# A change to a kernel

A Trainium2 kernel in Tile for eight cores. Each change is traced through the code before it is run; then its result is given, and at the end why.

## The inputs

From the reference program:

~~~python
D_MODEL = 2048
BATCH = 1
SEQ = 256
DEPTH = 2
N_A_LAYERS = DEPTH // 2
N_B_LAYERS = DEPTH - N_A_LAYERS
MLA_HEADS = 16
Q_LORA = 512
KV_LORA = 512
QK_NOPE = 128
QK_ROPE = 64
QK_HEAD = QK_NOPE + QK_ROPE
V_HEAD = 128
MLA_WIDTH = MLA_HEADS * V_HEAD
A_IN_COLS = Q_LORA + KV_LORA + QK_ROPE + MLA_WIDTH
ROPE_THETA = 10000.0
Q_BLOCK = 128
DIL_GROUPS = ((128, 1), (512, 4), (2048, 16))
N_GROUPS = 3
DIL_HEADS = 16
DIL_HEAD_DIM = 128
DIL_WIDTH = DIL_HEADS * DIL_HEAD_DIM
B_Q_COLS = N_GROUPS * DIL_WIDTH
B_IN_COLS = B_Q_COLS + DIL_WIDTH
KV_SHARED_COLS = 2 * N_GROUPS * DIL_WIDTH
LOOKBACK = 128
BAND_BLK = 128
ALIBI_MAX = 8.0
EPS = 1e-6
NEG_INF = -1e30
kernel_name = "yoco_mla_dilated_alibi_hybrid"
_drawn_inputs = setup_float32
def setup_float32(seed: int = 0) -> dict:
    key = jax.random.key(0)
    ks = jax.random.split(key, 20)
    f32 = jnp.float32
    def w(k, shape, fan_in):
        return jax.random.normal(k, shape, f32) * (fan_in ** -0.5)
    def gain(k, shape):
        return 1.0 + 0.02 * jax.random.normal(k, shape, f32)
    nA, nB = N_A_LAYERS, N_B_LAYERS
    return {
        "x": jax.random.normal(ks[0], (BATCH, SEQ, D_MODEL), f32),
        "a_ln": gain(ks[1], (nA, D_MODEL)),
        "a_w_in": w(ks[2], (nA, D_MODEL, A_IN_COLS), D_MODEL),
        "a_ln_q": gain(ks[3], (nA, Q_LORA)),
        "a_w_q_up": w(ks[4], (nA, Q_LORA, MLA_HEADS * QK_HEAD), Q_LORA),
        "a_ln_kv": gain(ks[5], (nA, KV_LORA)),
        "a_w_kv_up": w(ks[6], (nA, KV_LORA, MLA_HEADS * (QK_NOPE + V_HEAD)), KV_LORA),
        "a_q_norm": gain(ks[7], (nA, QK_HEAD)),
        "a_k_norm": gain(ks[8], (nA, QK_HEAD)),
        "a_w_o": w(ks[9], (nA, MLA_WIDTH, D_MODEL), MLA_WIDTH),
        "kv_ln": gain(ks[10], (D_MODEL,)),
        "kv_w": w(ks[11], (D_MODEL, KV_SHARED_COLS), D_MODEL),
        "kv_k_norm": gain(ks[12], (N_GROUPS, DIL_HEAD_DIM)),
        "b_ln": gain(ks[13], (nB, D_MODEL)),
        "b_w_in": w(ks[14], (nB, D_MODEL, B_IN_COLS), D_MODEL),
        "b_q_norm": gain(ks[15], (nB, N_GROUPS, DIL_HEAD_DIM)),
        "b_w_o": w(ks[16], (nB, DIL_WIDTH, D_MODEL), DIL_WIDTH),
    }
def setup_float32(seed=0):
    import zlib
    import numpy as np
    out = dict(_drawn_inputs(seed))
    spreads = {}
    factors = {'a_ln': 8.0,
     'a_ln_q': 8.0,
     'a_ln_kv': 8.0,
     'a_q_norm': 8.0,
     'a_k_norm': 8.0,
     'kv_ln': 8.0,
     'kv_k_norm': 8.0,
     'b_ln': 8.0,
     'b_q_norm': 8.0}
    for name, (base, spread) in spreads.items():
        noise = np.random.default_rng([zlib.crc32(name.encode()), seed]).standard_normal(out[name].shape)
        drawn = base * np.exp(spread * noise) if base else spread * noise
        out[name] = __import__('jax').numpy.asarray(drawn.astype(out[name].dtype))
    for name, factor in factors.items():
        out[name] = (out[name] * factor).astype(out[name].dtype)
    return out
def setup_inputs():
    return {k: jnp.asarray(v).astype(jnp.bfloat16) for k, v in setup_float32(0).items()}
~~~

## The kernel

This version passes the check below. Parts that the changes do not touch are left out, as marked.

~~~python
import math
import ml_dtypes
import numpy as np
import concourse.bass as bass
from concourse import mybir
F32 = mybir.dt.float32
F16 = mybir.dt.float16
BF = mybir.dt.bfloat16
ACT = mybir.ActivationFunctionType
ALU = mybir.AluOpType
AX = mybir.AxisListType.X
GROUPS = [list(range(8))]
EPS = 1e-6
NB = 2
KT = 16
DILS = (1, 4, 16)
NEG = -1e30
DEPTH = 4
def input_shard_spec():
    return {}
def _tables():
    p = np.arange(128)
    ident = np.eye(128, dtype=np.float32)
    half = 32
# ... lines 25 to 34 left out
    mask_a = np.where(rel >= 0, 0.0, NEG).astype(np.float32)
    slopes = 2.0 ** (-8.0 * np.arange(1, 17, dtype=np.float32) / 16.0)
    valid = [(rel >= 0) & (rel % d == 0) & (rel // d <= 128) for d in DILS]
    bias = np.empty((8, 128, 2, 3, 256), np.float32)
# ... lines 39 to 44 left out
def kernel(tc, ins, outs):
    nc = tc.nc
    out = outs[0]
    V, S, T, G = nc.vector, nc.scalar, nc.tensor, nc.gpsimd
# ... lines 49 to 53 left out
    with ExitStack() as es:
        wp = es.enter_context(tc.sbuf_pool(name="weights", bufs=1))
        ap = es.enter_context(tc.sbuf_pool(name="acts", bufs=1))
        sp = es.enter_context(tc.sbuf_pool(name="small", bufs=2))
# ... lines 58 to 60 left out
        po = es.enter_context(tc.psum_pool(name="ps_o", bufs=1))
# ... lines 62 to 65 left out
        def A(shape, dt, name):
            return ap.tile(shape, dt, name=name)
        def W(shape, name, tag=None):
            return wp.tile(shape, BF, name=name, tag=tag or name)
        def tiny(n, name, dt=F32):
            return sp.tile([128, n], dt, name=name, tag=name)
        payc = [A([128, 258], BF, f"payc{b}") for b in range(NB)]
        evc = [A([128, 8, 258], BF, f"evc{b}") for b in range(NB)]
        payo = [A([128, 2, 128], F16, f"payo{b}") for b in range(NB)]
# ... lines 75 to 81 left out
        payg = [A([128, 2, 128], F16, f"payg{b}") for b in range(NB)]
# ... lines 83 to 89 left out
        def gather(ev, pay):
            sem = next(sem_it)
            inc = cc.remote_dma_broadcast_einops(ev, pay, remote_sem=sem, repeat="R p f -> S p R f")
            cc.wait_inc(sem, inc, acquire=[ev])
# ... lines 94 to 99 left out
        mask_a = cb[:, 128:384]
        xt = ap.tile([128, NB, 2048], BF, name="xt", tag="xt")
        w_in = ins["a_w_in"][0].rearrange("(k p) c -> p k c", p=128)
        wc = W([128, KT, 128], "wc", "wc")
        wkv = W([128, 4, 512], "wkv")
# ... lines 105 to 107 left out
        def ldx(b, h):
            nc.sync.dma_start(out=xt[:, b, 1024 * h:1024 * h + 1024], in_=x_d[b * 128:(b + 1) * 128, 1024 * h:1024 * h + 1024])
# ... lines 110 to 112 left out
        def ldv(nm, row, n):
            v_d = ins[nm]
            src = v_d[:, :] if nm == "kv_k_norm" else (v_d[0] if len(v_d.shape) > 1 else v_d[:])
            if len(src.shape) == 1:
                src = src.rearrange("(k p) -> k p", p=128)
            nc.sync.dma_start(out=vec[row:row + n, :], in_=src)
# ... lines 119 to 131 left out
        def ld(dst, src):
            i = nc.sync.dma_start(out=dst, in_=src)
            if len(chain) >= DEPTH:
                tc.add_manual_dep(i.ins, chain[-DEPTH].ins.name,
                                  mybir.DependencyInfo(mybir.DependencyClass.Sync, mybir.DependencyReason.DATA))
            chain.append(i)
        wp_ = W([128, KT, 64], "wp_")
        wg = W([128, KT, 256], "wg", "wg")
# ... lines 140 to 155 left out
        sl = bass.ds(pid * 256, 256)
        def load_b(dst, src):
            for q in range(4):
                ks = slice(4 * q, 4 * q + 4)
                ld(dst[:, ks], src[:, ks])
# ... lines 161 to 172 left out
        V.tensor_copy(id32[:], idb)
        id16 = A([128, 128], F16, "id16")
        V.tensor_copy(id16[:], idb)
        id16q = A([128, 128], F16, "id16q")
        V.tensor_scalar(out=id16q[:], in0=idb, scalar1=0.25, scalar2=None, op0=ALU.mult)
        ones = A([128, 1], BF, "ones")
        V.memset(ones[:], 1.0)
# ... lines 180 to 184 left out
        def rsqrt(dst, src, bias=0.0):
            t = sp.tile([128, 8], F32, name="lnt", tag="lnt")
            n = src.shape[-1]
            S.activation(t[:, 0:n], src, ACT.Ln, bias=bias)
            S.activation(dst, t[:, 0:n], ACT.Exp, scale=-0.5)
        def silu_pre(gps, r, tag):
            nr = tiny(1, "nr")
            V.tensor_scalar(out=nr[:], in0=r, scalar1=-1.0, scalar2=None, op0=ALU.mult)
            e = sp.tile([128, 256], F32, name="sil_e", tag="sil_e", bufs=1)
            S.activation(e[:], gps, ACT.Exp, scale=nr[:])
            V.tensor_scalar(out=e[:], in0=e[:], scalar1=1.0, scalar2=1e18, op0=ALU.add, op1=ALU.min)
            S.activation(e[:], e[:], ACT.Ln)
            S.activation(e[:], e[:], ACT.Exp, scale=-1.0)
            sg = sp.tile([128, 256], F16, name="sil_g", tag="sil_g")
            V.scalar_tensor_tensor(out=sg[:], in0=gps, scalar=r, in1=e[:], op0=ALU.mult, op1=ALU.mult)
            return sg
        def silu_T(sg, dst):
            ps = pt.tile([128, 2, 128], F16, name="sil_p", tag="tp")
            for j in range(2):
                T.transpose(ps[:, j, :], sg[:, 128 * j:128 * j + 128], id16[:])
            S.copy(dst, ps[:])
        xT = ap.tile([128, KT, 256], BF, name="xT", tag="xT")
        wch = W([128, KT, 128], "wch", "wch")
        wcl = W([128, KT, 128], "wcl", "wcl")
        wph = W([128, KT, 64], "wph", "wc")
        wg16 = wg[:].bitcast(F16)
        zt = sp.tile([128, 768], F32, name="zt", tag="sbuf_s")
        zb = zt[:, 0:256].bitcast(BF)
        V.memset(zb, 0.0)
        sgA = A([128, NB, 2, 128], F16, "sgA")
        krope = A([128, NB, 64], F32, "krope")
        khi = A([128, 3, 256], BF, "khi")
        klo = A([128, 3, 256], BF, "klo")
        vA = A([128, NB, 2, 128], F16, "vA")
        xsT = A([128, 2, 256], F32, "xsT")
        e1s, rxs, ixs, spes, rxq = [], [], [], [], []
        for b in range(NB):
            e1s.append(A([128, 1], F32, f"e1_{b}"))
            rxs.append(A([128, 1], F32, f"rx_{b}"))
            ixs.append(A([128, 1], F32, f"ix_{b}"))
            rxq.append(A([128, 1], F32, f"rxq_{b}"))
            spes.append(A([128, 1], F32, f"spe_{b}"))
        def ropef(dst, src, b, nh):
            c = rope_c[b].unsqueeze(1).to_broadcast([128, nh, 64])
            s0 = rope_s[b][:, 0:32].unsqueeze(1).to_broadcast([128, nh, 32])
            s1 = rope_s[b][:, 32:64].unsqueeze(1).to_broadcast([128, nh, 32])
            t1 = sp.tile([128, 2, 64], F32, name="rp1", tag="rp1")
            t2 = sp.tile([128, 2, 64], F32, name="rp2", tag="rp2")
            V.tensor_tensor(out=t1[:, 0:nh, :], in0=src, in1=c, op=ALU.mult)
            V.tensor_tensor(out=t2[:, 0:nh, 0:32], in0=src[:, :, 32:64], in1=s0, op=ALU.mult)
            V.tensor_tensor(out=t2[:, 0:nh, 32:64], in0=src[:, :, 0:32], in1=s1, op=ALU.mult)
            V.tensor_tensor(out=dst, in0=t1[:, 0:nh, :], in1=t2[:, 0:nh, :], op=ALU.add)
        def warm(n, z):
            wz = pm.tile([128, 512], F32, name="warm", tag="mm")
            for i in range(n):
                T.matmul(wz[:], z[:, 0:128], z, start=True, stop=True)
        gst = {}
        KORD = list(range(2, KT)) + [0, 1]
        KORD2 = list(range(4, KT)) + [2, 3, 0, 1]
        def split_wc():
            for k in (0, 1):
                pr = sp.tile([128, 128], F32, name="wcp", tag="kn", bufs=2)
# ... lines 247 to 251 left out
            for k in KORD2[:-2]:
                if k > 3:
                    S.activation(wch[:, k, :], wc[:, k, :], ACT.Copy, scale=gT[:, k:k + 1])
                V.scalar_tensor_tensor(out=wcl[:, k, :], in0=wc[:, k, :], scalar=gT[:, k:k + 1],
                                       in1=wch[:, k, :], op0=ALU.mult, op1=ALU.subtract)
        def split_wp():
            prs = []
            for h in range(2):
                ks = slice(8 * h, 8 * h + 8)
                pr = sp.tile([128, 768], F32, name="wpr", tag="sbuf_s")
                pv_ = pr[:, 0:512].rearrange("p (k c) -> p k c", k=8)
                V.tensor_tensor(out=pv_, in0=wp_[:, ks, :], in1=gT[:, ks].unsqueeze(2).to_broadcast([128, 8, 64]), op=ALU.mult)
                prs.append(pv_)
            for h in range(2):
                ks = slice(8 * h, 8 * h + 8)
                S.copy(wph[:, ks, :], prs[h])
            for h in range(2):
                ks = slice(8 * h, 8 * h + 8)
                V.tensor_tensor(out=wp_[:, ks, :], in0=prs[h], in1=wph[:, ks, :], op=ALU.subtract)
        def split_wg(eng):
            for k in range(KT):
                if eng == "pool" and k % 8 >= 3:
                    G.tensor_scalar(out=wg16[:, k, :], in0=wg[:, k, :], scalar1=gT[:, k:k + 1], scalar2=1.0, op0=ALU.mult, op1=ALU.mult)
                if eng == "dve" and k % 8 < 3:
                    V.tensor_scalar(out=wg16[:, k, :], in0=wg[:, k, :], scalar1=gT[:, k:k + 1], scalar2=None, op0=ALU.mult)
        def vec_A():
            pv = po.tile([128, 16], BF, name="pvA", tag="o")
            T.transpose(pv[:], vecA[:], cb[0:16, 0:16])
            V.tensor_copy(gT[:, 0:16], pv[:])
        def vec_rest():
            pv = po.tile([128, 46], BF, name="pv", tag="o")
            T.transpose(pv[:], vec[:], cb[0:46, 0:46])
            V.tensor_copy(gT[:, 16:62], pv[:])
            nc.gpsimd.tensor_copy(lnc[:], gT[:, bass.ds(pidp + 48, 1)])
            nc.gpsimd.tensor_copy(gown[:, 0, :], gT[:, bass.ds(pidp * 2 + 16, 2)])
            nc.gpsimd.tensor_copy(gown[:, 1, :], gT[:, bass.ds(pidp * 2 + 32, 2)])
        def x_T(b, qs=range(4)):
            tk = slice(128 * b, 128 * b + 128)
            for q in qs:
                ps = pt.tile([128, 4, 128], BF, name="xps", tag="tp")
                for i in range(4):
                    k = 4 * q + i
                    T.transpose(ps[:, i, :], xt[:, b, 128 * k:128 * k + 128], idb)
                if q % 2:
                    V.tensor_copy(xT[:, 4 * q:4 * q + 4, tk], ps[:])
                else:
                    S.copy(xT[:, 4 * q:4 * q + 4, tk], ps[:])
        def a_stage1(b):
            tk = slice(128 * b, 128 * b + 128)
            cps = pm.tile([128, 128], F32, name="cps", tag="mm")
            for k in KORD:
                T.matmul(cps[:], wch[:, k, :], xT[:, k, tk], start=(k == 2), stop=False)
                T.matmul(cps[:], wcl[:, k, :], xT[:, k, tk], start=False, stop=(k == 1))
            sq = sp.tile([128, 128], BF, name="csq", tag="csq", bufs=1)
            S.activation(sq[:], cps[:], ACT.Square)
            V.tensor_scalar(out=payc[b][:, 0:128], in0=cps[:], scalar1=lnc[:], scalar2=None, op0=ALU.mult)
            V.scalar_tensor_tensor(out=payc[b][:, 128:256], in0=cps[:], scalar=lnc[:], in1=payc[b][:, 0:128],
                                   op0=ALU.mult, op1=ALU.subtract)
            gst["sq", b] = sq
        def a_stage1b(b):
            ssp = po.tile([128, 1], F32, name="ssp", tag="o")
            T.matmul(ssp[:], gst["sq", b][:], ones[:], start=True, stop=True)
            V.tensor_copy(payc[b][:, 256:257], ssp[:])
            V.tensor_tensor(out=payc[b][:, 257:258], in0=ssp[:], in1=payc[b][:, 256:257], op=ALU.subtract)
            gather(evc[b][:], payc[b][:])
        def x_stats(b):
            ssx = tiny(2, "ssx")
            for h in range(2):
                junk = sp.tile([128, 768], F32, name="xsq", tag="sbuf_s")
                S.activation(junk[:, 0:512].bitcast(BF), xt[:, b, 1024 * h:1024 * h + 1024], ACT.Square, accum_out=ssx[:, h:h + 1])
            V.tensor_tensor(out=ixs[b][:], in0=ssx[:, 0:1], in1=ssx[:, 1:2], op=ALU.add)
            V.tensor_scalar(out=ixs[b][:], in0=ixs[b][:], scalar1=1.0 / 2048, scalar2=EPS, op0=ALU.mult, op1=ALU.add)
            V.tensor_scalar(out=e1s[b][:], in0=ixs[b][:], scalar1=EPS, scalar2=None, op0=ALU.mult)
            rsqrt(rxs[b][:], ixs[b][:])
            V.tensor_scalar(out=rxq[b][:], in0=rxs[b][:], scalar1=192 ** -0.5, scalar2=None, op0=ALU.mult)
        def a_kpe(b):
            tk = slice(128 * b, 128 * b + 128)
            kps = pm.tile([128, 64], F32, name="kps", tag="mm")
            for k in range(KT):
                T.matmul(kps[:], xT[:, k, tk], wph[:, k, :], start=(k == 0), stop=False)
                T.matmul(kps[:], xT[:, k, tk], wp_[:, k, :], start=False, stop=(k == KT - 1))
            junk2 = sp.tile([128, 64], BF, name="pesq", tag="pesq", bufs=1)
            S.activation(junk2[:], kps[:], ACT.Square, scale=rxq[b][:], accum_out=spes[b][:])
            kg = sp.tile([128, 1, 64], F32, name="kg", tag="kg")
            V.scalar_tensor_tensor(out=kg[:, 0, :], in0=kps[:], scalar=rxs[b][:], in1=gB[:, 1, 128:192], op0=ALU.mult, op1=ALU.mult)
            ropef(krope[:, b:b + 1, :], kg[:], b, 1)
        def a_gate(b):
            tk = slice(128 * b, 128 * b + 128)
            gps = pm.tile([128, 256], F32, name="gps", tag="mm")
            for k in range(KT):
                T.matmul(gps[:], xT[:, k, tk], wg16[:, k, :], start=(k == 0), stop=(k == KT - 1))
            gst["gps", b] = gps
        def a_silu(b):
            gst[b] = silu_pre(gst["gps", b][:], rxs[b][:], f"A{b}")
        def a_gate_T(b):
            tk = slice(128 * b, 128 * b + 128)
            silu_T(gst[b], sgA[:, b])
            ps = pt.tile([128, 2, 128], BF, name="xsp", tag="tp")
            for j in range(2):
                T.transpose(ps[:, j, :], xs[:, b, 128 * j:128 * j + 128], idb)
            V.tensor_scalar(out=xsT[:, :, tk], in0=ps[:], scalar1=1.0 / 16, scalar2=None, op0=ALU.mult)
        def softmax(parts, n):
            ms, ss, res = [], [], []
            for ps, scale, bia in parts:
                s = sp.tile([128, 768], F32, name="sbuf_s", tag="sbuf_s")
                dst = s[:, 0:n].rearrange("p (g k) -> p g k", g=ps.shape[1]) if len(ps.shape) == 3 else s[:, 0:n]
                m = tiny(1, "mx")
                if scale is None:
                    V.tensor_tensor(out=dst, in0=ps, in1=bia, op=ALU.add)
                else:
                    V.scalar_tensor_tensor(out=dst, in0=ps, scalar=scale, in1=bia, op0=ALU.mult, op1=ALU.add)
                V.tensor_reduce(out=m[:], in_=s[:, 0:n], axis=AX, op=ALU.max, negate=True)
                ms.append(m)
                ss.append(s)
            dens = []
            for s, m in zip(ss, ms):
                den = tiny(1, "den")
                P = sp.tile([128, 768], F16, name="P", tag="P")
                S.activation(P[:, 0:n], s[:, 0:n], ACT.Exp, bias=m[:], accum_out=den[:])
                dens.append((P, den))
            for P, den in dens:
                V.reciprocal(den[:], den[:])
                dg = sp.tile([128, 128], F16, name="dg", tag="dg")
                V.tensor_scalar(out=dg[:], in0=id16[:], scalar1=den[:], scalar2=None, op0=ALU.mult)
                res.append((P, dg))
            return res
        def p_transpose(P, dg, n):
            PT = sp.tile([128, 768], F16, name="PT", tag="PT")
            nt = n // 128
            step = 3 if nt == 6 else 4
            for s0 in range(0, nt, step):
                s1 = min(nt, s0 + step)
                pp = pt.tile([128, 512], F32, name="ptp", tag="tp")
                for s in range(s0, s1):
                    T.matmul(pp[:, 128 * (s - s0):128 * (s - s0) + 128], P[:, 128 * s:128 * s + 128], dg[:],
                             start=True, stop=True)
                if s0 == 0:
                    V.tensor_copy(PT[:, 128 * s0:128 * s1], pp[:, 0:128 * (s1 - s0)])
                else:
                    S.copy(PT[:, 128 * s0:128 * s1], pp[:, 0:128 * (s1 - s0)])
            return PT
        def pv_mul(PT, n, vtile, sg, dst):
            nt = n // 128
            o = po.tile([128, 128], F32, name="ops", tag="o")
            for s in range(nt):
                T.matmul(o[:], vtile(s), PT[:, 128 * s:128 * s + 128], start=(s == 0), stop=(s == nt - 1))
            V.scalar_tensor_tensor(out=dst, in0=o[:], scalar=1.0 / 64, in1=sg, op0=ALU.mult, op1=ALU.mult)
        class A2:
            def __init__(self, b):
                self.b = b
                self.nk = 128 * (b + 1)
                self.R = tiny(8, "R")
                self.sst = tiny(4, "sst")
            def kv(self):
                b = self.b
                self.kvps = kvps = pm.tile([128, 2, 256], F32, name="kvps", tag="mm")
                for i in range(4):
                    for hl in range(2):
                        T.matmul(kvps[:], evc[b][:, 4 + i, 128 * hl:128 * hl + 128], wkv[:, i, :],
                                 start=(i == 0 and hl == 0), stop=(i == 3 and hl == 1))
            def pre(self):
                b = self.b
                red = tiny(2, "red")
                V.tensor_reduce(out=red[:], in_=evc[b][:, :, 256:258].rearrange("p (t r) o -> p t r o", t=2),
                                axis=mybir.AxisListType.XY, op=ALU.add)
                self.it = it = tiny(2, "it")
                V.tensor_scalar(out=it[:], in0=red[:], scalar1=1.0 / 512, scalar2=e1s[b][:], op0=ALU.mult, op1=ALU.add)
                self.tq = tiny(1, "tq")
                V.tensor_scalar(out=self.tq[:], in0=it[:, 0:1], scalar1=192 * EPS, scalar2=None, op0=ALU.mult)
                self.w = w = tiny(1, "w")
                V.tensor_scalar(out=w[:], in0=spes[b][:], scalar1=EPS, scalar2=it[:, 1:2], op0=ALU.add, op1=ALU.mult)
                self.rkv = rkv = tiny(1, "rkv")
                rsqrt(rkv[:], it[:, 1:2])
            def kvpost(self):
                b = self.b
                it, rkv, kvps = self.it, self.rkv, self.kvps
                R, sst = self.R, self.sst
                jq = sp.tile([128, 192], BF, name="jq", tag="jq", bufs=1)
                for j in range(2):
                    S.activation(jq[:, 0:128], kvps[:, j, 0:128], ACT.Square, scale=192 ** -0.5, accum_out=sst[:, 2 + j:3 + j])
                rsqrt(R[:, 2:4], sst[:, 2:4], self.w[:])
                self.kn = kn = sp.tile([128, 2, 128], F32, name="kn", tag="kn")
                self.kpe = kpe = sp.tile([128, 2, 64], F32, name="kpe", tag="kpe")
                V.tensor_scalar(out=R[:, 4:6], in0=R[:, 2:4], scalar1=it[:, 1:2], scalar2=rkv[:], op0=ALU.mult, op1=ALU.mult)
                for j in range(2):
                    V.scalar_tensor_tensor(out=kn[:, j, :], in0=kvps[:, j, 0:128], scalar=R[:, 2 + j:3 + j],
                                           in1=gB[:, 1, 0:128], op0=ALU.mult, op1=ALU.mult)
                for j in range(2):
                    V.tensor_scalar(out=kpe[:, j, :], in0=krope[:, b, :], scalar1=R[:, 4 + j:5 + j], scalar2=None, op0=ALU.mult)
            def vpost(self):
                S.activation(vA[:, self.b], self.kvps[:, :, 128:256], ACT.Copy, scale=self.rkv[:])
            def q(self):
                b = self.b
                self.qps = qps = pm.tile([128, 2, 192], F32, name="qps", tag="mm")
                for i in range(4):
                    for hl in range(2):
                        T.matmul(qps[:], evc[b][:, i, 128 * hl:128 * hl + 128], wq[:, i, :],
                                 start=(i == 0 and hl == 0), stop=(i == 3 and hl == 1))
            def qpost(self):
                b, qps = self.b, self.qps
                self.qg = qg = sp.tile([128, 2, 192], F32, name="qg", tag="qg", bufs=1)
                V.tensor_tensor(out=qg[:], in0=qps[:], in1=gB[:, 0, :].unsqueeze(1).to_broadcast([128, 2, 192]), op=ALU.mult)
                self.qpe = qpe = sp.tile([128, 2, 64], F32, name="qpe", tag="qpe", bufs=1)
                ropef(qpe[:], qg[:, :, 128:192], b, 2)
                jq = sp.tile([128, 192], BF, name="jq", tag="jq", bufs=1)
                for j in range(2):
                    S.activation(jq[:], qps[:, j, :], ACT.Square, accum_out=self.sst[:, j:j + 1])
                rsqrt(self.R[:, 0:2], self.sst[:, 0:2], self.tq[:])
            def tsplit(self, n0, n1, pe, hi, lo):
                ps = pt.tile([128, 3, 128], F32, name="qkp", tag="tp")
                T.transpose(ps[:, 0, :], n0, id32[:])
                T.transpose(ps[:, 1, :], n1, id32[:])
                T.transpose(ps[:, 2, :], pe[:].rearrange("p a b -> p (a b)"), id32[:])
                S.copy(hi, ps[:])
                V.tensor_tensor(out=lo, in0=ps[:], in1=hi, op=ALU.subtract)
            def tk(self):
                tk = slice(128 * self.b, 128 * self.b + 128)
                self.tsplit(self.kn[:, 0, :], self.kn[:, 1, :], self.kpe, khi[:, :, tk], klo[:, :, tk])
            def tq_(self):
                self.qhi = sp.tile([128, 3, 128], BF, name="qhi", tag="qhi", bufs=1)
                self.qlo = sp.tile([128, 3, 128], BF, name="qlo", tag="qlo", bufs=1)
                self.tsplit(self.qg[:, 0, 0:128], self.qg[:, 1, 0:128], self.qpe, self.qhi[:], self.qlo[:])
            def scores(self):
                nk, R = self.nk, self.R
                qhi, qlo = self.qhi, self.qlo
                sc2 = psc.tile([128, 2, 512], F32, name="scA", tag="sc")
                for j in range(2):
                    sc = sc2[:, j, 0:nk]
                    pairs = ((qhi, khi), (qhi, klo), (qlo, khi))
                    for n, (qa, ka) in enumerate(pairs):
                        T.matmul(sc, qa[:, j, :], ka[:, j, 0:nk], start=(n == 0), stop=False)
                    for n, (qa, ka) in enumerate(pairs):
                        ps_ = slice(64 * j, 64 * j + 64)
                        T.matmul(sc, qa[ps_, 2, :], ka[ps_, 2, 0:nk], start=False, stop=(n == 2))
                self.sc2 = sc2
            def soft(self):
                nk, R, sc2 = self.nk, self.R, self.sc2
                gst["att", self.b] = softmax([(sc2[:, j, 0:nk], R[:, j:j + 1], mask_a[:, 256 - nk:256]) for j in range(2)], nk)
        def a_stage2b(b):
            nk = 128 * (b + 1)
            res = gst["att", b]
            PTs = [p_transpose(P, dg, nk) for P, dg in res]
            for j in range(2):
                pv_mul(PTs[j], nk, lambda q, j=j: vA[:, q, j, :], sgA[:, b, j, :], payo[b][:, j, :])
            gather(evo[b][:], payo[b][:].rearrange("p a b -> p (a b)"))
        def a_stage3(b):
            tk = slice(128 * b, 128 * b + 128)
            hp = pm.tile([128, 2, 128], F32, name="hp", tag="mm")
            for cb in range(2):
                for k in range(KT):
                    T.matmul(hp[:, cb, :], wo[:, k, 128 * cb:128 * cb + 128], evo[b][:, k // 2, 128 * (k % 2):128 * (k % 2) + 128],
                             start=(k == 0), stop=(k == KT - 1))
            V.scalar_tensor_tensor(out=payh[b][:], in0=hp[:], scalar=4.0, in1=xsT[:, :, tk], op0=ALU.mult, op1=ALU.add)
            for g, ev in ((0, evk), (1, evb)):
                for cb in range(2):
                    V.tensor_scalar(out=payk[b][:, g, cb, :], in0=payh[b][:, cb, :], scalar1=gown[:, g, cb:cb + 1], scalar2=None, op0=ALU.mult)
                gather(ev[b][:], payk[b][:, g].rearrange("p a b -> p (a b)"))
            sq = sp.tile([128, 2, 128], BF, name="hsq", tag="hsq", bufs=1)
            S.activation(sq[:], payh[b][:], ACT.Square)
            ssp = po.tile([128, 1], F32, name="hss", tag="o")
            for cb in range(2):
                T.matmul(ssp[:], sq[:, cb, :], ones[:], start=(cb == 0), stop=(cb == 1))
            V.tensor_copy(pays[b][:], ssp[:])
            gather(evs[b][:], pays[b][:])
        kTb = A([128, 6, 256], F16, "kTb")
        vB = A([128, NB, 3, 2, 128], F16, "vB")
        sgB = A([128, NB, 2, 128], F16, "sgB")
        class BBlock:
            def __init__(self, b):
                self.b = b
                self.tk = slice(128 * b, 128 * b + 128)
                self.nk = 128 * (b + 1)
                self.hk = evk[b][:].rearrange("p r (c t) -> p (r c) t", c=2)
                self.hb = evb[b][:].rearrange("p r (c t) -> p (r c) t", c=2)
                mh = tiny(1, "mh")
                V.tensor_reduce(out=mh[:], in_=evs[b][:].rearrange("p r o -> p (r o)"), axis=AX, op=ALU.add)
                V.tensor_scalar(out=mh[:], in0=mh[:], scalar1=1.0 / 2048, scalar2=EPS / 256, op0=ALU.mult, op1=ALU.add)
                self.r16 = tiny(1, "r16")
                rsqrt(self.r16[:], mh[:])
                self.e2 = tiny(1, "e2")
                V.tensor_scalar(out=self.e2[:], in0=mh[:], scalar1=EPS, scalar2=None, op0=ALU.mult)
                self.e2k = tiny(1, "e2k")
                V.tensor_scalar(out=self.e2k[:], in0=mh[:], scalar1=128 * EPS, scalar2=None, op0=ALU.mult)
                self.qTb = sp.tile([128, 6, 128], F16, name="qTb", tag="qTb")
            def half(self, ps, c0, lhs, rhs):
                w = rhs(0).free_size()
                for k in range(KT):
                    T.matmul(ps[:, c0:c0 + w], lhs[:, k, :], rhs(k), start=(k == 0), stop=(k == KT - 1))
            def bank(self):
                return pm.tile([128, 512], F32, name="bps", tag="mm")
            def norm(self, ps, items):
                n = len(items)
                ss = tiny(4, "bss")
                jb = sp.tile([128, 128], BF, name="jb", tag="jb")
# ... lines 546 to 554 left out
                nrm = sp.tile([128, 512], F16, name="nrm", tag="nrm")
# ... lines 556 to 559 left out
            def norm_T(self, nrm, items):
                n = len(items)
                tp = pt.tile([128, 4, 128], F16, name="btp", tag="tp")
                for i in range(n):
                    T.transpose(tp[:, i, :], nrm[:, 128 * i:128 * i + 128], id16[:])
                for i in range(0, n, 2):
                    isq, t = items[i]
                    dst = self.qTb[:, t:t + 2, :] if isq else kTb[:, t:t + 2, self.tk]
                    gcol = (59 if isq else 56) + t // 2
                    S.activation(dst, tp[:, i:i + 2, :], ACT.Copy, scale=gT[:, gcol:gcol + 1])
            IT = ([(False, 0), (False, 1), (False, 2), (False, 3)],
                  [(False, 4), (False, 5), (True, 0), (True, 1)],
                  [(True, 2), (True, 3), (True, 4), (True, 5)])
            def m0(self):
                self.p0 = self.bank()
                self.half(self.p0, 0, self.hk, lambda k: wk[:, k, 0:2, :])
            def m1(self):
                self.p1 = self.bank()
                self.half(self.p1, 0, self.hk, lambda k: wk[:, k, 2, :])
                self.half(self.p1, 256, self.hb, lambda k: wqb[:, k, 0, :])
            def m2(self):
                self.p2 = self.bank()
                self.half(self.p2, 0, self.hb, lambda k: wqb[:, k, 1:3, :])
            def n(self, i):
                setattr(self, f"n{i}", self.norm(getattr(self, f"p{i}"), self.IT[i]))
            def t(self, i):
                self.norm_T(getattr(self, f"n{i}"), self.IT[i])
            def m3a(self):
                self.p3 = self.bank()
                self.half(self.p3, 0, self.hb, lambda k: wgb[:, k, :])
            def m3b(self):
                self.half(self.p3, 256, self.hk, lambda k: wv0[:, k, :])
            def sil(self):
                b = self.b
                self.sg = silu_pre(self.p3[:, 0:256], self.r16[:], f"B{b}")
                V.tensor_scalar(out=vB[:, b, 0], in0=self.p3[:, 256:512].rearrange("p (j d) -> p j d", j=2), scalar1=self.r16[:],
                                scalar2=None, op0=ALU.mult)
            def t3(self):
                silu_T(self.sg, sgB[:, self.b])
            def m4(self, g):
                if g == 1:
                    self.p4 = self.bank()
                self.half(self.p4, 256 * (g - 1), self.hk, lambda k: wv12[:, k, g - 1, :])
            def v4(self):
                b, p4 = self.b, self.p4
                src = p4[:].rearrange("p (g j d) -> p g j d", g=2, j=2)
                S.activation(vB[:, b, 1], src[:, 0], ACT.Copy, scale=self.r16[:])
                V.tensor_scalar(out=vB[:, b, 2], in0=src[:, 1], scalar1=self.r16[:], scalar2=None, op0=ALU.mult)
            def scores(self, j):
                nk = self.nk
                sc = psc.tile([128, 1024], F32, name="scB", tag="sc")
                for g in range(3):
                    T.matmul(sc[:, nk * g:nk * g + nk], self.qTb[:, 2 * g + j, :], kTb[:, 2 * g + j, 0:nk], start=True, stop=True)
                self.sc = (sc[:, 0:3 * nk].rearrange("p (g k) -> p g k", g=3), None, bias[:, j, :, 256 - nk:256])
            def soft(self):
                return softmax([self.sc], 3 * self.nk)[0]
            def ptr(self, pd):
                return p_transpose(pd[0], pd[1], 3 * self.nk)
            def pvm(self, PT, j):
                b, nt = self.b, self.b + 1
                pv_mul(PT, 3 * self.nk, lambda q: vB[:, q % nt, q // nt, j, :], sgB[:, b, j, :], payg[b][:, j, :])
            def send(self):
                gather(evg[self.b], payg[self.b][:].rearrange("p a b -> p (a b)"))
            def proj(self):
                b = self.b
                yp = pm.tile([128, 256], F32, name="yp", tag="mm")
                for k in range(KT):
                    T.matmul(yp[:], evg[b][:, k // 2, 128 * (k % 2):128 * (k % 2) + 128], wo2[:, k, :],
                             start=(k == 0), stop=False, skip_group_check=True)
                for cb in range(2):
                    T.matmul(yp[:, 128 * cb:128 * cb + 128], payh[b][:, cb, :], id16q[:], start=False, stop=(cb == 1),
                             skip_group_check=True)
                S.activation(payf[b][:], yp[:], ACT.Copy, scale=64.0)
                gather(evf[b], payf[b][:])
                nc.sync.dma_start(out=out[0, self.tk, :], in_=evf[b].rearrange("p r c -> p (r c)"))
        vec_A()
        warm(14, zb)
        split_wc()
        x_T(0)
        vec_rest()
        a_stage1(0)
        x_T(1, (0, 1))
        a_stage1b(0)
        x_T(1, (2, 3))
        split_wp()
        a_stage1(1)
        x_stats(0)
        a_kpe(0)
        a_stage1b(1)
        x_stats(1)
        a_kpe(1)
        split_wg("pool")
        a0, a1 = A2(0), A2(1)
        warm(4, wkv[:, 0, :])
        a0.q()
        a0.pre()
        a0.qpost()
        a0.kv()
        split_wg("dve")
        a0.kvpost()
        a0.tq_()
        a_gate(0)
        a0.tk()
        a0.vpost()
        a0.scores()
        a_silu(0)
        a0.soft()
        a1.q()
        a_gate_T(0)
        a_stage2b(0)
        a1.pre()
        a1.qpost()
        a1.kv()
        a1.kvpost()
        a1.tq_()
        a_gate(1)
        a_stage3(0)
        a1.tk()
        a1.vpost()
        a1.scores()
        a_silu(1)
        a1.soft()
        a_gate_T(1)
        a_stage2b(1)
        bias = ap.tile([128, 2, 3, 256], F32, name="bias", tag="xt")
        wgb = W([128, KT, 256], "wgb", "wg")
        load_b(wgb[:, :, :], bin_d[:, :, 3, sl])
        wv0 = ap.tile([128, KT, 256], BF, name="wv0", tag="xT")
        load_b(wv0[:, :, :], kv_d[:, :, 3, sl])
        ld(bias[:], bias_d[bass.ds(pid * 128, 128), :].rearrange("p (h g k) -> p h g k", h=2, g=3))
        wv12 = W([128, KT, 2, 256], "wv12")
        for g in range(2):
            load_b(wv12[:, :, g, :], kv_d[:, :, 4 + g, sl])
        wo2 = W([128, KT, 256], "wo2", "wo")
        load_b(wo2[:, :, :], ins["b_w_o"][0].rearrange("(k p) c -> p k c", p=128)[:, :, sl])
        B0 = BBlock(0)
        B0.m0()
        a_stage3(1)
        B0.n(0)
        B0.m1()
        B0.n(1)
        B0.t(0)
        B0.m2()
        B0.n(2)
        B0.t(1)
        B0.m3a()
        B0.t(2)
        B0.m3b()
        B0.scores(0)
        s00 = B0.soft()
        B0.sil()
        B0.m4(1)
        B0.scores(1)
        s01 = B0.soft()
        B0.m4(2)
        B0.v4()
        B1 = BBlock(1)
        B1.m0()
        B0.t3()
        PT0 = B0.ptr(s00)
        PT1 = B0.ptr(s01)
        B1.n(0)
        B1.m1()
        B0.pvm(PT0, 0)
        B0.pvm(PT1, 1)
        B0.send()
        B1.n(1)
        B1.t(0)
        B1.m2()
        B1.n(2)
        B1.t(1)
        B1.m3a()
        B1.t(2)
        B0.proj()
        B1.m3b()
        B1.scores(0)
        s10 = B1.soft()
        B1.m4(1)
        B1.scores(1)
        s11 = B1.soft()
        B1.sil()
        B1.m4(2)
        PT0 = B1.ptr(s10)
        B1.v4()
        B1.t3()
        PT1 = B1.ptr(s11)
        B1.pvm(PT0, 0)
        B1.pvm(PT1, 1)
        B1.send()
        warm(9, wo2[:, 0:2, :].rearrange("p k c -> p (k c)"))
        B1.proj()
~~~

## The check

Each version is built for the chip and then run in the instruction-level simulator with its race detector on. The run must end, and the outputs must be finite and agree with the reference within bounds. A version can fail by a data race, a semaphore race, a deadlock, NaN or inf, wrong values, a read of memory that it has not written, or a refusal by the build. The simulator fills memory that was never written with NaN and refuses most reads of bytes that still belong to an earlier tile. Tile gives a tile its slot at its first write; tiles of one tag take their slots in the order in which the code first writes them, while other ready work may be reordered; a deadlock over slots is found when the kernel is built.

## Change 1, to the kernel above

~~~diff
--- before.py
+++ after.py
@@ -187,17 +187,21 @@
             n = src.shape[-1]
             S.activation(t[:, 0:n], src, ACT.Ln, bias=bias)
             S.activation(dst, t[:, 0:n], ACT.Exp, scale=-0.5)
-        def silu_pre(gps, r, tag):
-            nr = tiny(1, "nr")
-            V.tensor_scalar(out=nr[:], in0=r, scalar1=-1.0, scalar2=None, op0=ALU.mult)
-            e = sp.tile([128, 256], F32, name="sil_e", tag="sil_e", bufs=1)
-            S.activation(e[:], gps, ACT.Exp, scale=nr[:])
-            V.tensor_scalar(out=e[:], in0=e[:], scalar1=1.0, scalar2=1e18, op0=ALU.add, op1=ALU.min)
-            S.activation(e[:], e[:], ACT.Ln)
-            S.activation(e[:], e[:], ACT.Exp, scale=-1.0)
-            sg = sp.tile([128, 256], F16, name="sil_g", tag="sil_g")
-            V.scalar_tensor_tensor(out=sg[:], in0=gps, scalar=r, in1=e[:], op0=ALU.mult, op1=ALU.mult)
-            return sg
+        class Silu:
+            def __init__(self, gps, r):
+                self.gps, self.r = gps, r
+                nr = tiny(1, "nr")
+                V.tensor_scalar(out=nr[:], in0=r, scalar1=-1.0, scalar2=None, op0=ALU.mult)
+                self.e = sp.tile([128, 256], F32, name="sil_e", tag="sil_e", bufs=1)
+                S.activation(self.e[:], gps, ACT.Exp, scale=nr[:])
+            def s2(self):
+                V.tensor_scalar(out=self.e[:], in0=self.e[:], scalar1=1.0, scalar2=1e18, op0=ALU.add, op1=ALU.min)
+            def s3(self):
+                S.activation(self.e[:], self.e[:], ACT.Ln)
+                S.activation(self.e[:], self.e[:], ACT.Exp, scale=-1.0)
+            def s4(self):
+                self.sg = sp.tile([128, 256], F16, name="sil_g", tag="sil_g")
+                V.scalar_tensor_tensor(out=self.sg[:], in0=self.gps, scalar=self.r, in1=self.e[:], op0=ALU.mult, op1=ALU.mult)
         def silu_T(sg, dst):
             ps = pt.tile([128, 2, 128], F16, name="sil_p", tag="tp")
             for j in range(2):
@@ -262,6 +266,7 @@
                 pv_ = pr[:, 0:512].rearrange("p (k c) -> p k c", k=8)
                 V.tensor_tensor(out=pv_, in0=wp_[:, ks, :], in1=gT[:, ks].unsqueeze(2).to_broadcast([128, 8, 64]), op=ALU.mult)
                 prs.append(pv_)
+            x_stats(0)
             for h in range(2):
                 ks = slice(8 * h, 8 * h + 8)
                 S.copy(wph[:, ks, :], prs[h])
@@ -270,9 +275,9 @@
                 V.tensor_tensor(out=wp_[:, ks, :], in0=prs[h], in1=wph[:, ks, :], op=ALU.subtract)
         def split_wg(eng):
             for k in range(KT):
-                if eng == "pool" and k % 8 >= 3:
+                if eng == "pool" and k % 8 >= 5:
                     G.tensor_scalar(out=wg16[:, k, :], in0=wg[:, k, :], scalar1=gT[:, k:k + 1], scalar2=1.0, op0=ALU.mult, op1=ALU.mult)
-                if eng == "dve" and k % 8 < 3:
+                if eng == "dve" and k % 8 < 5:
                     V.tensor_scalar(out=wg16[:, k, :], in0=wg[:, k, :], scalar1=gT[:, k:k + 1], scalar2=None, op0=ALU.mult)
         def vec_A():
             pv = po.tile([128, 16], BF, name="pvA", tag="o")
@@ -315,11 +320,12 @@
             V.tensor_tensor(out=payc[b][:, 257:258], in0=ssp[:], in1=payc[b][:, 256:257], op=ALU.subtract)
             gather(evc[b][:], payc[b][:])
         def x_stats(b):
-            ssx = tiny(2, "ssx")
-            for h in range(2):
-                junk = sp.tile([128, 768], F32, name="xsq", tag="sbuf_s")
-                S.activation(junk[:, 0:512].bitcast(BF), xt[:, b, 1024 * h:1024 * h + 1024], ACT.Square, accum_out=ssx[:, h:h + 1])
-            V.tensor_tensor(out=ixs[b][:], in0=ssx[:, 0:1], in1=ssx[:, 1:2], op=ALU.add)
+            ssx = tiny(3, "ssx")
+            for h in range(3):
+                c0, c1 = 768 * h, min(2048, 768 * h + 768)
+                junk = sp.tile([128, 768], BF, name="xsq", tag="P")
+                S.activation(junk[:, 0:c1 - c0], xt[:, b, c0:c1], ACT.Square, accum_out=ssx[:, h:h + 1])
+            V.tensor_reduce(out=ixs[b][:], in_=ssx[:], axis=AX, op=ALU.add)
             V.tensor_scalar(out=ixs[b][:], in0=ixs[b][:], scalar1=1.0 / 2048, scalar2=EPS, op0=ALU.mult, op1=ALU.add)
             V.tensor_scalar(out=e1s[b][:], in0=ixs[b][:], scalar1=EPS, scalar2=None, op0=ALU.mult)
             rsqrt(rxs[b][:], ixs[b][:])
@@ -342,39 +348,43 @@
                 T.matmul(gps[:], xT[:, k, tk], wg16[:, k, :], start=(k == 0), stop=(k == KT - 1))
             gst["gps", b] = gps
         def a_silu(b):
-            gst[b] = silu_pre(gst["gps", b][:], rxs[b][:], f"A{b}")
-        def a_gate_T(b):
+            return Silu(gst["gps", b][:], rxs[b][:])
+        def a_gate_T(b, sil):
             tk = slice(128 * b, 128 * b + 128)
-            silu_T(gst[b], sgA[:, b])
+            silu_T(sil.sg, sgA[:, b])
             ps = pt.tile([128, 2, 128], BF, name="xsp", tag="tp")
             for j in range(2):
                 T.transpose(ps[:, j, :], xs[:, b, 128 * j:128 * j + 128], idb)
             V.tensor_scalar(out=xsT[:, :, tk], in0=ps[:], scalar1=1.0 / 16, scalar2=None, op0=ALU.mult)
-        def softmax(parts, n):
-            ms, ss, res = [], [], []
-            for ps, scale, bia in parts:
-                s = sp.tile([128, 768], F32, name="sbuf_s", tag="sbuf_s")
-                dst = s[:, 0:n].rearrange("p (g k) -> p g k", g=ps.shape[1]) if len(ps.shape) == 3 else s[:, 0:n]
-                m = tiny(1, "mx")
-                if scale is None:
-                    V.tensor_tensor(out=dst, in0=ps, in1=bia, op=ALU.add)
-                else:
-                    V.scalar_tensor_tensor(out=dst, in0=ps, scalar=scale, in1=bia, op0=ALU.mult, op1=ALU.add)
-                V.tensor_reduce(out=m[:], in_=s[:, 0:n], axis=AX, op=ALU.max, negate=True)
-                ms.append(m)
-                ss.append(s)
-            dens = []
-            for s, m in zip(ss, ms):
-                den = tiny(1, "den")
-                P = sp.tile([128, 768], F16, name="P", tag="P")
-                S.activation(P[:, 0:n], s[:, 0:n], ACT.Exp, bias=m[:], accum_out=den[:])
-                dens.append((P, den))
-            for P, den in dens:
-                V.reciprocal(den[:], den[:])
-                dg = sp.tile([128, 128], F16, name="dg", tag="dg")
-                V.tensor_scalar(out=dg[:], in0=id16[:], scalar1=den[:], scalar2=None, op0=ALU.mult)
-                res.append((P, dg))
-            return res
+        class Soft:
+            def __init__(self, parts, n):
+                self.n, self.ms, self.ss, self.dens = n, [], [], []
+                for ps, scale, bia in parts:
+                    s = sp.tile([128, 768], F32, name="sbuf_s", tag="sbuf_s")
+                    dst = s[:, 0:n].rearrange("p (g k) -> p g k", g=ps.shape[1]) if len(ps.shape) == 3 else s[:, 0:n]
+                    m = tiny(1, "mx")
+                    if scale is None:
+                        V.tensor_tensor(out=dst, in0=ps, in1=bia, op=ALU.add)
+                    else:
+                        V.scalar_tensor_tensor(out=dst, in0=ps, scalar=scale, in1=bia, op0=ALU.mult, op1=ALU.add)
+                    V.tensor_reduce(out=m[:], in_=s[:, 0:n], axis=AX, op=ALU.max, negate=True)
+                    self.ms.append(m)
+                    self.ss.append(s)
+            def exp(self):
+                n = self.n
+                for s, m in zip(self.ss, self.ms):
+                    den = tiny(1, "den")
+                    P = sp.tile([128, 768], F16, name="P", tag="P")
+                    S.activation(P[:, 0:n], s[:, 0:n], ACT.Exp, bias=m[:], accum_out=den[:])
+                    self.dens.append((P, den))
+            def fin(self):
+                self.res = []
+                for P, den in self.dens:
+                    V.reciprocal(den[:], den[:])
+                    dg = sp.tile([128, 128], F16, name="dg", tag="dg")
+                    V.tensor_scalar(out=dg[:], in0=id16[:], scalar1=den[:], scalar2=None, op0=ALU.mult)
+                    self.res.append((P, dg))
+                return self.res
         def p_transpose(P, dg, n):
             PT = sp.tile([128, 768], F16, name="PT", tag="PT")
             nt = n // 128
@@ -390,11 +400,12 @@
                 else:
                     S.copy(PT[:, 128 * s0:128 * s1], pp[:, 0:128 * (s1 - s0)])
             return PT
-        def pv_mul(PT, n, vtile, sg, dst):
+        def pv_mul(PTs, n, vtile, sg, dst):
             nt = n // 128
-            o = po.tile([128, 128], F32, name="ops", tag="o")
-            for s in range(nt):
-                T.matmul(o[:], vtile(s), PT[:, 128 * s:128 * s + 128], start=(s == 0), stop=(s == nt - 1))
+            o = po.tile([128, 2, 128], F32, name="ops", tag="o")
+            for j in range(2):
+                for s in range(nt):
+                    T.matmul(o[:, j, :], vtile(s, j), PTs[j][:, 128 * s:128 * s + 128], start=(s == 0), stop=(s == nt - 1))
             V.scalar_tensor_tensor(out=dst, in0=o[:], scalar=1.0 / 64, in1=sg, op0=ALU.mult, op1=ALU.mult)
         class A2:
             def __init__(self, b):
@@ -486,13 +497,11 @@
                 self.sc2 = sc2
             def soft(self):
                 nk, R, sc2 = self.nk, self.R, self.sc2
-                gst["att", self.b] = softmax([(sc2[:, j, 0:nk], R[:, j:j + 1], mask_a[:, 256 - nk:256]) for j in range(2)], nk)
-        def a_stage2b(b):
+                return Soft([(sc2[:, j, 0:nk], R[:, j:j + 1], mask_a[:, 256 - nk:256]) for j in range(2)], nk)
+        def a_stage2b(b, so):
             nk = 128 * (b + 1)
-            res = gst["att", b]
-            PTs = [p_transpose(P, dg, nk) for P, dg in res]
-            for j in range(2):
-                pv_mul(PTs[j], nk, lambda q, j=j: vA[:, q, j, :], sgA[:, b, j, :], payo[b][:, j, :])
+            PTs = [p_transpose(P, dg, nk) for P, dg in so.res]
+            pv_mul(PTs, nk, lambda q, j: vA[:, q, j, :], sgA[:, b], payo[b][:])
             gather(evo[b][:], payo[b][:].rearrange("p a b -> p (a b)"))
         def a_stage3(b):
             tk = slice(128 * b, 128 * b + 128)
@@ -591,20 +600,22 @@
                 self.half(self.p3, 256, self.hk, lambda k: wv0[:, k, :])
             def sil(self):
                 b = self.b
-                self.sg = silu_pre(self.p3[:, 0:256], self.r16[:], f"B{b}")
-                V.tensor_scalar(out=vB[:, b, 0], in0=self.p3[:, 256:512].rearrange("p (j d) -> p j d", j=2), scalar1=self.r16[:],
+                self.si = Silu(self.p3[:, 0:256], self.r16[:])
+            def t3(self):
+                silu_T(self.si.sg, sgB[:, self.b])
+            def m4(self, g):
+                self.p4 = self.bank()
+                self.half(self.p4, 0, self.hk, lambda k: wv12[:, k, g - 1, :])
+            def v4(self, g):
+                b = self.b
+                src = self.p4[:, 0:256].rearrange("p (j d) -> p j d", j=2)
+                if g == 1:
+                    S.activation(vB[:, b, g], src, ACT.Copy, scale=self.r16[:])
+                else:
+                    V.tensor_scalar(out=vB[:, b, g], in0=src, scalar1=self.r16[:], scalar2=None, op0=ALU.mult)
+            def v0(self):
+                V.tensor_scalar(out=vB[:, self.b, 0], in0=self.p3[:, 256:512].rearrange("p (j d) -> p j d", j=2), scalar1=self.r16[:],
                                 scalar2=None, op0=ALU.mult)
-            def t3(self):
-                silu_T(self.sg, sgB[:, self.b])
-            def m4(self, g):
-                if g == 1:
-                    self.p4 = self.bank()
-                self.half(self.p4, 256 * (g - 1), self.hk, lambda k: wv12[:, k, g - 1, :])
-            def v4(self):
-                b, p4 = self.b, self.p4
-                src = p4[:].rearrange("p (g j d) -> p g j d", g=2, j=2)
-                S.activation(vB[:, b, 1], src[:, 0], ACT.Copy, scale=self.r16[:])
-                V.tensor_scalar(out=vB[:, b, 2], in0=src[:, 1], scalar1=self.r16[:], scalar2=None, op0=ALU.mult)
             def scores(self, j):
                 nk = self.nk
                 sc = psc.tile([128, 1024], F32, name="scB", tag="sc")
@@ -612,12 +623,12 @@
                     T.matmul(sc[:, nk * g:nk * g + nk], self.qTb[:, 2 * g + j, :], kTb[:, 2 * g + j, 0:nk], start=True, stop=True)
                 self.sc = (sc[:, 0:3 * nk].rearrange("p (g k) -> p g k", g=3), None, bias[:, j, :, 256 - nk:256])
             def soft(self):
-                return softmax([self.sc], 3 * self.nk)[0]
-            def ptr(self, pd):
-                return p_transpose(pd[0], pd[1], 3 * self.nk)
-            def pvm(self, PT, j):
+                return Soft([self.sc], 3 * self.nk)
+            def ptr(self, so):
+                return p_transpose(so.res[0][0], so.res[0][1], 3 * self.nk)
+            def pvm(self, PTs):
                 b, nt = self.b, self.b + 1
-                pv_mul(PT, 3 * self.nk, lambda q: vB[:, q % nt, q // nt, j, :], sgB[:, b, j, :], payg[b][:, j, :])
+                pv_mul(PTs, 3 * self.nk, lambda q, j: vB[:, q % nt, q // nt, j, :], sgB[:, b], payg[b][:])
             def send(self):
                 gather(evg[self.b], payg[self.b][:].rearrange("p a b -> p (a b)"))
             def proj(self):
@@ -643,44 +654,50 @@
         x_T(1, (2, 3))
         split_wp()
         a_stage1(1)
-        x_stats(0)
+        a0, a1 = A2(0), A2(1)
+        a0.q()
+        a_stage1b(1)
         a_kpe(0)
-        a_stage1b(1)
-        x_stats(1)
-        a_kpe(1)
-        split_wg("pool")
-        a0, a1 = A2(0), A2(1)
-        warm(4, wkv[:, 0, :])
-        a0.q()
         a0.pre()
         a0.qpost()
+        split_wg("pool")
         a0.kv()
         split_wg("dve")
         a0.kvpost()
         a0.tq_()
         a_gate(0)
+        si0 = a_silu(0)
+        si0.s2()
         a0.tk()
+        si0.s3()
+        si0.s4()
+        a0.scores()
+        x_stats(1)
+        a_kpe(1)
         a0.vpost()
-        a0.scores()
-        a_silu(0)
-        a0.soft()
+        so0 = a0.soft()
+        so0.exp()
         a1.q()
-        a_gate_T(0)
-        a_stage2b(0)
+        a_gate_T(0, si0)
+        so0.fin()
+        a_stage2b(0, so0)
         a1.pre()
         a1.qpost()
         a1.kv()
         a1.kvpost()
         a1.tq_()
+        a_stage3(0)
         a_gate(1)
-        a_stage3(0)
+        si1 = a_silu(1)
+        si1.s2()
         a1.tk()
+        si1.s3()
+        si1.s4()
+        a1.scores()
         a1.vpost()
-        a1.scores()
-        a_silu(1)
-        a1.soft()
-        a_gate_T(1)
-        a_stage2b(1)
+        so1 = a1.soft()
+        so1.exp()
+        so1.fin()
         bias = ap.tile([128, 2, 3, 256], F32, name="bias", tag="xt")
         wgb = W([128, KT, 256], "wgb", "wg")
         load_b(wgb[:, :, :], bin_d[:, :, 3, sl])
@@ -694,25 +711,36 @@
         load_b(wo2[:, :, :], ins["b_w_o"][0].rearrange("(k p) c -> p k c", p=128)[:, :, sl])
         B0 = BBlock(0)
         B0.m0()
-        a_stage3(1)
+        a_gate_T(1, si1)
+        a_stage2b(1, so1)
         B0.n(0)
         B0.m1()
+        a_stage3(1)
         B0.n(1)
         B0.t(0)
         B0.m2()
         B0.n(2)
         B0.t(1)
         B0.m3a()
+        B0.m3b()
         B0.t(2)
-        B0.m3b()
+        B0.sil()
+        B0.si.s2()
+        B0.si.s3()
+        B0.si.s4()
+        B0.v0()
+        B0.m4(1)
         B0.scores(0)
         s00 = B0.soft()
-        B0.sil()
-        B0.m4(1)
+        s00.exp()
+        B0.v4(1)
+        B0.m4(2)
         B0.scores(1)
         s01 = B0.soft()
-        B0.m4(2)
-        B0.v4()
+        s00.fin()
+        s01.exp()
+        B0.v4(2)
+        s01.fin()
         B1 = BBlock(1)
         B1.m0()
         B0.t3()
@@ -720,8 +748,7 @@
         PT1 = B0.ptr(s01)
         B1.n(0)
         B1.m1()
-        B0.pvm(PT0, 0)
-        B0.pvm(PT1, 1)
+        B0.pvm([PT0, PT1])
         B0.send()
         B1.n(1)
         B1.t(0)
@@ -731,20 +758,28 @@
         B1.m3a()
         B1.t(2)
         B0.proj()
-        B1.m3b()
         B1.scores(0)
         s10 = B1.soft()
-        B1.m4(1)
+        s10.exp()
+        B1.m3b()
+        B1.sil()
+        B1.si.s2()
+        B1.si.s3()
+        B1.si.s4()
+        B1.v0()
+        s10.fin()
         B1.scores(1)
         s11 = B1.soft()
-        B1.sil()
+        s11.exp()
+        B1.m4(1)
+        B1.v4(1)
+        PT0 = B1.ptr(s10)
+        B1.t3()
+        s11.fin()
         B1.m4(2)
-        PT0 = B1.ptr(s10)
-        B1.v4()
-        B1.t3()
+        B1.v4(2)
         PT1 = B1.ptr(s11)
-        B1.pvm(PT0, 0)
-        B1.pvm(PT1, 1)
+        B1.pvm([PT0, PT1])
         B1.send()
-        warm(9, wo2[:, 0:2, :].rearrange("p k c -> p (k c)"))
+        warm(7, wo2[:, 0:2, :].rearrange("p k c -> p (k c)"))
         B1.proj()
~~~

### Trace

1. Hunks in diff order.
 - `silu_pre` becomes class `Silu` with stages s2, s3, s4. Tags: nr, sil_e (bufs=1), sil_g.
 - `split_wp` calls `x_stats(0)` between the products and the copies.
 - `split_wg`: the Pool/Vector boundary moves from 3 to 5.
 - `x_stats`: three BF pieces on tag "P", `ssx` 3 wide, and one `tensor_reduce`.
 - `a_silu` and `a_gate_T` pass the object.
 - `softmax` becomes `Soft` with exp and fin (tags sbuf_s, mx, den, P, dg).
 - `pv_mul` does both heads in one `[128, 2, 128]` F32 PSUM tile, tag "o".
 - `a_stage2b` takes `so`. `BBlock` gains `v0`, `v4(g)` and a fresh bank per `m4`.
 - The call order changes; `warm(4)` is removed and `warm(9)` becomes `warm(7)`.

2. `x_stats` arithmetic. For h = 0, 1, 2 the ranges are 0:768, 768:1536 and 1536:2048, together 2048 columns with no overlap. The junk tile holds 768 BF elements (1536 bytes), the size of an F16 P tile, so the slot does not grow. The three accumulator columns are all written, and `V.tensor_reduce(out=ixs[b][:], in_=ssx[:]` adds them in F32 along the free dimension, which is legal for Vector.

3. Can `x_stats(0)` inside `split_wp` starve a tag? The two `wpr` tiles hold both sbuf_s slots (sp has bufs=2) until the last subtraction. The old junk used sbuf_s, so at this place it would have asked for a third slot while both were held. The new line is `name="xsq", tag="P"`, and no P tile is live then. The three xsq tiles rotate through two slots, each with only its own writer. Closed.

4. P, den and dg in order. x_stats(0) and x_stats(1) both precede `so0.exp()`. so0's two P are read in `a_stage2b(0, so0)`, before `so1.exp()`. so1's two P stay live past `B0.m0()` until `a_stage2b(1, so1)`; the next P writer is `s00.exp()`, later. Then s00 and s01 take two slots and are freed by the two `B0.ptr` calls before `s10.exp()`. den: each is read in `fin`; s00 and s01 hold two, and s10.fin comes before s11.exp. dg has the same pairs: so1's two are read in a_stage2b(1), before s00.fin. sbuf_s: at most two between init and exp. No third holder appears.

5. Is every `res` set before it is read? so0.fin precedes a_stage2b(0); so1.fin precedes a_stage2b(1); s00.fin and s01.fin precede the ptr calls; s10.fin precedes `PT0 = B1.ptr(s10)`; s11.fin precedes `PT1 = B1.ptr(s11)`. Yes.

6. Silu. sil_e has one buffer: si0.s4 precedes si1's first Exp, si1.s4 precedes B0.sil, and B0's s4 precedes B1.sil. sil_g is written in s4 and read in a_gate_T or t3; at most two are live. All four stages are called for all four objects.

7. `split_wg`: k = 0..4 and 8..12 go to Vector, 5..7 and 13..15 to Pool, so sixteen in all. Each k rewrites its own slice in place through `wg16`; both calls precede `a_gate(0)`. The Pool operands are SBUF only.

8. `pv_mul`. o is 1024 bytes, one bank. Head 0's group finishes before head 1's `start`. The Trainium skill's PSUM page says a first matmul clears the bank's written bits but not its data, so head 0's finished sums remain. For b=1 in block B, nt = 6 and j runs 0, 1, writing o[:, 0] then o[:, 1]. The one Vector op has `[128,2,128]` for o, `sgA[:, b]` or `sgB[:, b]`, and payo or payg: shapes agree, with one PSUM input.

9. Moved reads in phase A. `a0.q()` reads evc[0], gathered in a_stage1b(0), earlier. `a0.pre` needs e1s[0] and spes[0], from split_wp and a_kpe(0). `a0.kvpost` reads krope[:, 0], from a_kpe(0). `a1.pre` and `a1.kvpost` need spes[1] and krope[:, 1]: a_kpe(1) comes after a0.scores and before a1.pre. `a_kpe(1)` needs rxq[1], and x_stats(1) is just above it. a0.rkv is read in vpost before a1.pre. qg, qpe, qhi and qlo (bufs=1) are last read by a0.tq_ or a0.scores, before a1 writes them.

10. Tag mm, whose count is in a left-out line. Sequence: qps0, kps0, kvps0, gps0, kps1, qps1, kvps1, hp0, gps1, p0, p1, hp1, p2, p3, p4, p4. Could kvps0, held until vpost behind kps1, form a cycle? By data, vpost reads kvps and rkv only, and neither depends on a_kpe(1); but vpost stands behind a_kpe(1) on Scalar, so kps1 needs a slot of tag mm beside kvps0. qps0 is held across kps0 in the same way: its last reads need only qps, gB and the rope tables, but kps0 needs a slot beside it. In B1, p3 is held across yp, so yp needs a slot beside it; m3b itself needs wv0 and hk, not yp. No cycle in the printed dependencies, if tag mm's count leaves those slots.

11. `m4`/`v4`. m4(2) rebinds `self.p4`. Is p4 for g=1 read first? B0: m4(1), v4(1), m4(2), v4(2); B1 the same. v0 is called once per block. All of vB[:, b, 0..2] is written before pvm. p3 is read by s4 and v0 after m3b.

12. Slots reused by late loads. bias takes "xt" (last reads in x_stats(1)), wgb takes "wg" and wv0 takes "xT" (last reads in a_gate(1)); all these reads come earlier in the code. wo2 takes "wo", which `a_stage3(1)` still reads, now after `B0.m1()`. Does anything before a_stage3(1) need wo2? a_gate_T(1), a_stage2b(1), m0, n(0) and m1 read xs, vA, wk, wqb and evk. wo2 is last on the `chain`, so no other `ld` waits behind it. It starts late, without a cycle; the gather's issuing queue is unseen, but the gather does not depend on wo2.

13. Gathers keep their order: evc0, evc1, evo0, stage3(0)'s three, evo1, stage3(1)'s three, evg0, evf0, evg1, evf1. So `next(sem_it)` gives each the same semaphore as before. Where evg and evf live is in left-out lines. Before payo[b] is sent, every evc[b] read has supplied its data; payh[b] follows all reads of evo[b].

14. a_stage2b(1) after B0.m0: sgA[:, 1] and xsT's second half come from a_gate_T(1, si1), just above it. a_stage3(1) follows. B0 needs only index 0 of evk, evb and evs. BBlock(1) needs evs[1], gathered in a_stage3(1), earlier.

15. Weighing. No certain fault was found. The riskiest new access is the junk write inside split_wp while both sbuf_s slots are held, closed by `tag="P"`. Next is wo2's wait on the moved a_stage3(1), closed because no reader before it needs wo2. The left-out pool sizes and gather buffers leave some doubt. The forecast is a pass.

Verdict before the run: it passes the check (chance of passing: 86 in 100).

### Result

The version passed the check.

## Why change 1 passed

A near version deadlocked:

~~~text
concourse.bass_interp.DeadlockException: Deadlock detected!
Tile xsq_415 (needed by I-416, InstActivation from kernel.py::326) is waiting for a slot of tag 'sbuf_s' of pool 'small' (bufs=2); all of that tag's slots are held by wpr_410, wpr_412.
Tile wgb_928 (needed by I-929, InstDMACopy from kernel.py::133) is waiting for a slot of tag 'wg' of pool 'weights' (bufs=1); all of that tag's slots are held by wg_176.
If the tiles on a line above must be live at the same time, raise bufs= for their tag or give some of them another tag.
Core 0, ins I-418, InstActivation from kernel.py::326 deadlocked waiting for instruction I-416, InstActivation from kernel.py::326 to start in instruction I-418
[cut]
~~~

From that version to this one:

~~~diff
--- before.py
+++ after.py
@@ -321,9 +321,10 @@
             gather(evc[b][:], payc[b][:])
         def x_stats(b):
-            ssx = tiny(2, "ssx")
-            for h in range(2):
-                junk = sp.tile([128, 768], F32, name="xsq", tag="sbuf_s")
-                S.activation(junk[:, 0:512].bitcast(BF), xt[:, b, 1024 * h:1024 * h + 1024], ACT.Square, accum_out=ssx[:, h:h + 1])
-            V.tensor_tensor(out=ixs[b][:], in0=ssx[:, 0:1], in1=ssx[:, 1:2], op=ALU.add)
+            ssx = tiny(3, "ssx")
+            for h in range(3):
+                c0, c1 = 768 * h, min(2048, 768 * h + 768)
+                junk = sp.tile([128, 768], BF, name="xsq", tag="P")
+                S.activation(junk[:, 0:c1 - c0], xt[:, b, c0:c1], ACT.Square, accum_out=ssx[:, h:h + 1])
+            V.tensor_reduce(out=ixs[b][:], in_=ssx[:], axis=AX, op=ALU.add)
             V.tensor_scalar(out=ixs[b][:], in0=ixs[b][:], scalar1=1.0 / 2048, scalar2=EPS, op0=ALU.mult, op1=ALU.add)
             V.tensor_scalar(out=e1s[b][:], in0=ixs[b][:], scalar1=EPS, scalar2=None, op0=ALU.mult)
~~~

The change could most easily have broken where `split_wp` now calls `x_stats(0)` between its products and its copies. At that place both `wpr` tiles of tag "sbuf_s" are live: the products have written them, and `S.copy(wph[:, ks, :], prs[h])` and the closing subtraction still have to read them. `sp` gives this tag two slots, so nothing of that tag can get a slot there.

The near version shows this. Its junk was `name="xsq", tag="sbuf_s"`, and the message says that `xsq_415` waits for a slot while "all of that tag's slots are held by wpr_410, wpr_412". Tiles of one tag are first written in code order, and the Square stands before the copies on Scalar, an order that the kernel's `manual_schedule` fixes; the slots come free only after reads that follow it. The `wgb_928` line is likely a consequence, since `wg` is not released once the program stops.

The passing version writes `junk = sp.tile([128, 768], BF, name="xsq", tag="P")`. No P tile is live there, and each xsq has only its own writer. In the kernel before the change `x_stats(0)` was called after `split_wp()` and `a_stage1(1)`, so the wpr readers stood before it in the code. The slot rule comes from the checker's description and the message.

On a chip. No chip run of this version is shown, and a pass in the simulator leaves that open.

The trace in hindsight. The forecast was right, and step 3 decided it: it names the two held `wpr` slots, the third request that the old junk would have made, and the tag that avoids it. Step 2's recount holds: 768 + 768 + 512 = 2048 columns, and 768 BF elements are 1536 bytes, as an F16 P tile. Step 7 holds: ten k on Vector, six on Pool. Step 8's 1024 bytes hold.

Step 3 is loose in one phrase: the `wpr` tile of h = 0 is last read by the first subtraction, so both slots are held until that one and only the second until the last. Step 10 rests on the left-out buffer count of tag mm, step 12 partly on left-out load lines, and step 13 on the unseen homes of evg and evf; the pass settles the slot questions of steps 10 and 12 at the build, and step 13 for the simulator only.

To carry over. When a call is moved between the write and the last read of tiles, count the slots of every tag it allocates against those tiles: with both slots held by tiles whose reads stand behind it in an engine order that `manual_schedule` fixes, scratch of the same tag cannot be placed.
